# A change to a kernel

A Trainium2 kernel in raw Bass. Each change is traced through the code before it is run; then its result is given, and at the end why.

## The inputs

From the reference program:

~~~python
D_MODEL = 1024
BATCH = 1
SEQ = 512
DEPTH = 1
GRID_W = 64
CTX_LEN = 256
N_MIXERS = 2
N_CONV_LAYERS = (DEPTH + N_MIXERS - 1) // N_MIXERS
N_DELTA_LAYERS = DEPTH // N_MIXERS
CONV_WIDTH = 31
DN_HEADS = 8
DN_HEAD_DIM = D_MODEL // DN_HEADS
DN_SHORT_CONV = 5
DN_CHUNK = 64
N_DIRS = 2
DN_QKV = 3 * D_MODEL
DN_IN = 4 * D_MODEL + 2 * N_DIRS * DN_HEADS
FFN_HIDDEN = 4 * D_MODEL
EPS = 1e-6
DEPTH_2 = 2
N_DIFF_HEADS = 6
DIFF_HEAD_DIM = 64
DIFF_V_DIM = 2 * DIFF_HEAD_DIM
N_FOURIER_GROUPS = 4
FOURIER_GROUP_DIM = 64
ATTN_QK_W = N_DIFF_HEADS * 2 * DIFF_HEAD_DIM
ATTN_V_W = N_DIFF_HEADS * DIFF_V_DIM
FOURIER_W = N_FOURIER_GROUPS * FOURIER_GROUP_DIM
EVEN_IN_W = 2 * ATTN_QK_W + ATTN_V_W + FOURIER_W
EVEN_MIX_W = ATTN_V_W + FOURIER_W
CONV_K = 3
N_EXPERTS = 16
EC_CAPACITY_FACTOR = 2
D_EXPERT = 1024
ROPE_BASE = 10000.0
Q_BLOCK = 128
N_EVEN = (DEPTH_2 + 1) // 2
N_ODD = DEPTH_2 // 2
_drawn_inputs = setup_inputs
def setup_inputs(seed=0):
    out = dict(first_inputs(seed))
    for name, value in second_inputs(seed + 1).items():
        if name != "x":
            out[name + "_2"] = value
    return out
def setup_inputs(seed=0):
    import zlib
    import numpy as np
    out = dict(_drawn_inputs(seed))
    spreads = {}
    factors = {'norm1_g': 8.0,
     'norm2_g': 4.751,
     'conv_b_pw1': 8.0,
     'conv_b_dw': 6.403,
     'conv_ln_g': 8.0,
     'conv_ln_b': 8.0,
     'conv_b_pw2': 6.919,
     'norm_mix_2': 4.344,
     'norm_ffn_2': 5.709,
     'attn_q_norm_2': 8.0,
     'attn_k_norm_2': 8.0,
     'lam_q2_2': 3.125,
     'lam_k2_2': 2.686,
     'attn_subln_2': 8.0}
    for name, (base, spread) in spreads.items():
        noise = np.random.default_rng([zlib.crc32(name.encode()), seed]).standard_normal(out[name].shape)
        drawn = base * np.exp(spread * noise) if base else spread * noise
        out[name] = __import__('jax').numpy.asarray(drawn.astype(out[name].dtype))
    for name, factor in factors.items():
        out[name] = (out[name] * factor).astype(out[name].dtype)
    return out
~~~

## The kernel

This version passes the check below. Parts that the changes do not touch are left out, as marked.

~~~python
from contextlib import ExitStack
import numpy as np
import concourse.bass as bass
from concourse import mybir
F32 = mybir.dt.float32
ALU = mybir.AluOpType
ACT = mybir.ActivationFunctionType
AX = mybir.AxisListType
P = 128
D = 1024
DT = D // P
N = 512
# ... lines 13 to 24 left out
HEADS = 6
HD = 64
QKW = HEADS * 2 * HD
# ... lines 28 to 38 left out
RING = 6
# ... lines 40 to 100 left out
def block_kernel(nc, A, out):
# ... lines 102 to 199 left out
    SECOND = len(stream)
# ... lines 201 to 220 left out
    with ExitStack() as ctx:
        def sb(name, shape, dt=F32):
            return ctx.enter_context(nc.sbuf_tensor(name, shape, dt))
        S = {}
# ... lines 225 to 227 left out
        psum = ctx.enter_context(nc.psum_tensor("psum", [P, 8, 512], F32))
# ... lines 229 to 246 left out
        eps = sb("eps", [P, 1])
# ... lines 248 to 255 left out
        small = sb("small", [P, 32])
# ... lines 257 to 311 left out
        qT = carve(ring, 0, HEADS, N)
        kT = carve(ring, HEADS * N, HEADS, NK)
# ... lines 314 to 322 left out
        aT = carve(arena, 4608, HEADS, N)
        o_ms = carve(arena, 8960, HEADS * P)
        o_inv = carve(arena, 9728, HEADS * P)
        o_parts = ((0, HEADS - 1), (HEADS - 1, HEADS))
        sum_sq = ntok[:, 16:40]
# ... lines 328 to 349 left out
        for name in (
# ... lines 351 to 360 left out
            "scores", "score_half", "neg_max", "probs", "sum_sq", "attn_ready", "attn_turned", "aT_sb", "pv_done", "o_in", "o_stat", "o_ms",
# ... lines 362 to 376 left out
        def score_set(b):
            return psum[:, 3 * b:3 * b + 3, :].rearrange("p a b -> p (a b)").rearrange("p (c k) -> p c k", c=2)
# ... lines 379 to 410 left out
        def _(sp):
# ... lines 412 to 421 left out
            def load_experts(layer):
# ... lines 423 to 426 left out
                if layer == 0:
                    sp.wait_ge(S["pv_done"], 2 * HEADS)
                s0 = 0 if layer == 0 else SECOND % RING
                gate, up, down = (A[f"moe_w_{x}_2"][layer].rearrange("e (h p k) n -> e p h (k n)", h=2, p=P)
                                  for x in ("gate", "up", "down"))
                with sp.Fori(0, PAIRS) as i:
# ... lines 433 to 436 left out
                    for m, (w, half, name, value) in enumerate(plan):
                        sp.wait_ge(S[name], value)
                        for e in range(2):
                            slot = (s0 + 2 * m + e) % RING
# ... lines 441 to 488 left out
        def _(pool):
            link_n = [0]
            def link(ins):
                link_n[0] += 1
                ins.then_inc(S["pool_link"], 1)
                pool.wait_ge(S["pool_link"], link_n[0])
            pool.memset(cpad[:, :, :], 0.0).then_inc(S["pads_zero"], 1)
            pool.memset(eps[:, :], EPS).then_inc(S["pads_zero"], 1)
            pool.memset(one[:, :], 1.0).then_inc(S["pads_zero"], 1)
            pool.memset(arena[:, 0:2 * UREP], 0.0).then_inc(S["pads_zero"], 1)
            def mod_bias(rnd):
# ... lines 500 to 503 left out
                for m, v in enumerate(slots):
# ... lines 505 to 507 left out
                    else:
                        link(ins)
                pool.wait_ge(S["mod_ready"], rnd + 1)
            def sum_squares(n, heads=False):
                for j in range(1, SUMMED[n]):
                    g = DT * n + j - (DT - SUMMED[MIX1] if n > MIX1 else 0)
                    pool.wait_ge(S["sq_ready"], g + 1)
                    if j == 1:
# ... lines 516 to 518 left out
                        if heads:
                            pool.wait_ge(S["o_ready"], HEADS)
# ... lines 521 to 525 left out
            def make_gain(n, v, part, g):
                if made:
                    pool.wait_ge(S["gains"], made[-1])
                link(pool.tensor_scalar(gain1[:, :], modv[:, v, part:part + 8], 1.0, None, ALU.add))
# ... lines 530 to 600 left out
        def _(act):
# ... lines 602 to 617 left out
            def link(ins):
                link_n[0] += 1
                ins.then_inc(S["act_link"], 1)
                act.wait_ge(S["act_link"], link_n[0])
# ... lines 622 to 628 left out
            def root(n, width=N):
# ... lines 630 to 632 left out
                act.activation(rms[:, 0:width], psum[:, STAT, 0:width], ACT.Sqrt, bias=eps[:, 0:1])\
# ... lines 634 to 638 left out
            def token_root(n):
# ... lines 640 to 643 left out
                act.activation(n_tok[:, 0, :], psum[:, STAT, 0:NT], ACT.Sqrt, bias=eps[:, 0:1])\
# ... lines 645 to 741 left out
            def hid_square(dst, src, freed=None):
                ins = act.activation(dst, src, ACT.Relu)
                if freed is None:
                    link(ins)
# ... lines 746 to 779 left out
                elif not weighted:
                    ins = act.activation(dst.rearrange("p (i n) -> p i n", i=2), src, ACT.Square)
                else:
                    for i in range(2):
                        ins = act.activation(dst[:, H * i:H * i + H], src[:, i, :], ACT.Square,
                                             scale=vecT[:, COL["final_g"] + tile + i:COL["final_g"] + tile + i + 1])
                ins.then_inc(S["x_sq"], 1)
            act.wait_ge(*emptied(T_W2[1])(3))
            for tile in range(4):
                for c in range(2):
                    x_square(x_sq[2 * tile - 2 + c] if tile else x_sum[c], tile, 0, 1, c)
            act.wait_ge(S["ctx_in"], 16)
            act.wait_ge(S["tile_done"], T_W1[1] + 16)
            for t in range(CT):
                ins = act.activation(hT[:, 2 * t:2 * t + 2, :], ctx_tok[:, t, :].rearrange("p (a b) -> p a b", a=2), ACT.Square,
                                     accum_out=c_ms[:, t:t + 1])
            ins.then_inc(S["c_ms"], 1)
            act.wait_ge(S["c_ms"], 1)
            act.activation(c_rms, c_ms, ACT.Sqrt, scale=1.0 / D, bias=eps[:, 0:1]).then_inc(S["c_rms"], 1)
            act.wait_ge(S["x_mlp"], 2 * 3 + 1)
            act.wait_ge(S["x_sq_used"], 2)
            for c in range(2):
                x_square(x_sq[c], 6, H, 2, c)
            act.wait_ge(*emptied(T_W2[1])(5))
            act.wait_ge(S["x_sq_used"], 4)
            for c in range(2):
                x_square(x_sq[2 + c], 4, 0, 2, c)
            act.wait_ge(S["x_mlp"], 2 * 3 + 2)
            act.wait_ge(S["x_sq_used"], 6)
            x_square(x_sq[4], 6, 0, 2, 0)
            act.wait_ge(*emptied(T_W2[1])(7))
            x_square(x_sq[5], 4, H, 2, 0)
            act.wait_ge(S["x_ms_sb"], 2)
            act.activation(x_rms, x_ms, ACT.Sqrt).then_inc(S["x_rms"], 1)
            shift(MIX0, hT, modv[:, 1, 0:8])
            for m in range(4):
                act.wait_ge(S["tile_done"], T_C + m + 1)
                if m == 0:
                    act.wait_ge(S["gains"], 9)
                for i in range(2):
                    j = 2 * m + i
                    ins = act.activation(hcT[:, j, :], psum[:, (T_C + m) % 6, NC * i:NC * i + NC], ACT.Identity,
                                         scale=gain[:, 3, j:j + 1], bias=modv[:, 2, j:j + 1])
                ins.then_inc(FREE["act"], 1)
            act.wait_ge(S["lam_sum"], 2)
            act.activation(lam[:, 2:4], lam[:, 0:2], ACT.Exp).then_inc(S["lam_exp"], 1)
            def unit_in(u):
                kind, i, t = units[u]
                w = NC if kind == "c" else N
                act.wait_ge(S["tile_done"], t + 1)
                if u >= 4:
                    act.wait_ge(S["qk_done"], u - 3)
                if u >= 2:
                    act.wait_ge(S["qk_stat"], u - 1)
                act.activation(qs[:, u % 4, 0:w], psum[:, t % 6, 0:w], ACT.Copy).then_inc(S["qk_in"], 1)
                act.activation(sq[:, u % 2, 0:w], psum[:, t % 6, 0:w], ACT.Square).then_inc(FREE["act"], 1)
            def unit_root(u):
                w = NC if units[u][0] == "c" else N
                act.wait_ge(S["qk_stat"], u + 1)
                if u:
                    act.wait_ge(S["qk_normed"], u)
                act.activation(rms[:, 0:w], psum[:, STAT, 0:w], ACT.Sqrt, bias=eps[:, 0:1]).then_inc(S["qk_rms"], 1)
            u = 0
            for b, kind, i, t in in_tiles:
                if kind in "qkc":
                    unit_in(u)
                    if u:
                        unit_root(u - 1)
                    u += 1
                elif kind in "vw":
                    if u == len(units):
                        unit_root(u - 1)
                        u += 1
                    act.wait_ge(S["tile_done"], t + 1)
                    if kind == "v":
                        dst, src = vtok[:, i, 0:N], psum[:, t % 6, :]
                    else:
                        dst, src = vtok[:, i, N:QKW], psum[:, t % 6, 0:QKW - N]
                    act.activation(dst, src, ACT.Copy).then_inc(FREE["act"], 1)
            def exps(it):
                b = it % 2
                if it >= 2:
                    act.wait_ge(S["attn_ready"], it - 1)
                act.wait_ge(S["neg_max"], it + 1)
                for m in range(2):
                    act.activation(prob[:, 2 * b + m, :], score_set(b)[:, m, :], ACT.Exp,
                                   bias=small[:, 28 + 2 * b + m:29 + 2 * b + m],
                                   accum_out=small[:, 4 + 2 * b + m:5 + 2 * b + m]).then_inc(S["probs"], 1)
            def turn_in(it, part):
                act.wait_ge(S["attn_turned"], 2 * it + 1 + part)
                at = (it % 4) * P
                if part == 0:
                    if it >= 4:
                        act.wait_ge(S["pv_done"], it // 2 - 1)
                    src = psum[:, 6, :].rearrange("p (a b) -> p a b", a=4)
                    act.activation(aT[:, 0:4, at:at + P], src, ACT.Copy).then_inc(S["aT_sb"], 1)
                else:
                    src = (psum[:, 7, 256:512] if it % 2 else psum[:, 6, 0:256]).rearrange("p (a b) -> p a b", a=2)
                    act.activation(aT[:, 4:6, at:at + P], src, ACT.Copy).then_inc(S["aT_sb"], 1)
            def values_out(p):
                h, half = divmod(p, 2)
                act.wait_ge(S["pv_done"], p + 1)
                act.activation(hT[:, h, 256 * half:256 * half + 256], psum[:, 7, 0:256], ACT.Copy).then_inc(S["o_in"], 1)
                act.activation(sq[:, 0, 0:256], psum[:, 7, 0:256], ACT.Square).then_inc(S["o_in"], 1)
            def square_mean(p):
                act.wait_ge(S["o_stat"], p + 1)
                act.activation(o_ms[:, 64 * p:64 * p + 64], psum[:, 7, 0:64], ACT.Copy).then_inc(S["o_ms"], 1)
            def heads_root(part):
                lo, hi = o_parts[part]
                act.wait_ge(S["o_ms"], 2 * hi)
                act.activation(o_ms[:, P * lo:P * hi], o_ms[:, P * lo:P * hi], ACT.Sqrt)\
                    .then_inc(S["o_rms"], 1)
            exps(0)
            for it in range(4 * HEADS):
                if it + 1 < 4 * HEADS:
                    exps(it + 1)
                if it == 4 * HEADS - 2:
                    heads_root(0)
                turn_in(it, 0)
                if it >= 2 and it % 2 == 0:
                    values_out(it // 2 - 1)
                turn_in(it, 1)
                if it >= 2 and it % 2:
                    square_mean(it // 2 - 1)
            values_out(2 * HEADS - 1)
            square_mean(2 * HEADS - 1)
            heads_root(1)
            def logit_parts(layer):
                act.wait_ge(S["logit_parts"], layer + 1)
                act.activation(tmp[:, 0, :], psum[:, MISC, :], ACT.Copy).then_inc(S["logit_parts_sb"], 1)
            squares(FFN0, xT, emptied(T_WO), js=range(DT - 1))
            logit_parts(0)
            squares(FFN0, xT, emptied(T_WO), js=[DT - 1])
            def softmax(layer):
                act.wait_ge(S["sq_used"], DT * ROUTED[layer] + DT - (DT - SUMMED[MIX1] if layer else 0))
                act.activation(tok[:, 0, :], psum[:, STAT, 0:NT], ACT.Sqrt, bias=eps[:, 0:1]).then_inc(S["rms_ready"], 1)
                act.activation(tok[:, 2, 0:1], one[:, 0:1], ACT.Exp)
                for m, t in enumerate(T_H[layer]):
                    if m == 2:
                        act.wait_ge(S["logits_ready"], layer + 1)
                        act.activation(aff[:, :, :], logits[:, :, :], ACT.Exp).then_inc(S["soft_exp"], 1)
                    half, tt = divmod(m, NT)
                    act.wait_ge(S["tile_done"], t + 1)
                    act.activation(quarters(h_tok[:, tt, half * N:(half + 1) * N]),
                                   psum[:, t % 6, :].rearrange("s (p k) -> s p k", k=4), ACT.Copy)\
                        .then_inc(FREE["act"], 1)
            def experts(layer):
                def xs_half(n):
                    act.wait_ge(S["gathered"], 2 * n + 1)
                    for fj in range(4):
                        ins = act.activation(xsT[:, fj, :], psum[:, 6, fj * P:(fj + 1) * P], ACT.Identity,
                                             bias=affine_rows[:, 2 * layer + 1, 0, fj:fj + 1],
                                             scale=affine_rows[:, 2 * layer, 0, fj:fj + 1])
                    ins.then_inc(S["xs_act"], 1)
                def silus(n):
                    act.wait_ge(S["a_ready"], 2 * n + 1)
                    for half in range(2):
                        act.wait_ge(S["gate_done"], 2 * n + 1 + half)
                        act.activation(sil[:, half, :], psum[:, half, :], ACT.Silu).then_inc(S["sil_ready"], 1)
                def turned(n):
                    act.wait_ge(S["aT_done"], 2 * n + 1)
                    act.activation(aeT[:, 0:4, :], psum[:, 0, :].rearrange("p (a b) -> p a b", a=4), ACT.Copy)\
                        .then_inc(S["aT_act"], 1)
                def gsel_turned(n):
                    act.wait_ge(S["gselT_done"], n + 2)
                    act.activation(gselT, psum[:, 6, :], ACT.Copy).then_inc(S["gselT_sb"], 1)
# ... lines 946 to 986 left out
        def _(pe):
# ... lines 988 to 1046 left out
            def raw_logits(layer, js):
                if js[0] == 0:
                    pe.wait_ge(S["router_gain"], layer + 1)
                    if layer == 0:
                        pe.wait_ge(S["o_ready"], HEADS)
# ... lines 1052 to 1349 left out
                pe.matmul(psum[:, MISC, :], const("rope"), qs[:, u % 4, :], start=True, stop=True)\
                    .then_inc(S["qk_rot"], 1)
            u = 0
            first = True
            for b, kind, i, t in in_tiles:
                begin(t)
                w = arrived(pe, B_IN[b])
                if kind in "qkf":
                    col = {"q": i * P, "k": QKW + i * P, "f": 2 * QKW + QKW + i * P}[kind] - b * N
                    ins = dense(t, w, col, lambda k: hT[:, k, :], DT, ready=("h_ready", 8 * BIASED[MIX0]) if first else None)
                    first = False
                elif kind == "c":
                    pe.wait_ge(*emptied(T_C)(3))
                    ins = dense(t, w, QKW + i * P - b * N, lambda k: hcT[:, k, :], DT, width=NC)
                else:
                    width = N if kind == "v" else QKW - N
                    for k in range(DT):
                        src = hT[:, k, i * P:(i + 1) * P] if i < NT else hcT[:, k, (i - NT) * P:(i - NT + 1) * P]
                        ins = pe.matmul(psum[:, t % 6, 0:width], src, w[:, k, 0:width], start=k == 0, stop=k == DT - 1)
                ins.then_inc(S["tile_done"], 1)
                if kind in "qkc":
                    if u >= 1:
                        unit_stat(u - 1)
                    if u >= 2:
                        unit_rotate(u - 2)
                    u += 1
                elif kind == "v" and i < 2:
                    if i == 0:
                        unit_stat(u - 1)
                        unit_rotate(u - 2)
                    else:
                        unit_rotate(u - 1)
                elif kind == "v" and i == 2:
                    pe.wait_ge(S["qk_rms"], len(units))
                    x_widen(1)
            for t in range(NT):
                begin(T_F1 + t)
                pe.wait_ge(*emptied(in_tiles[-1][3])(0))
                for ft in range(2):
                    ins = pe.matmul(psum[:, (T_F1 + t) % 6, 256 * ft:256 * ft + 256], fT[:, ft, t * P:(t + 1) * P],
                                    const("dft_d"), start=ft == 0, stop=ft == 1, skip_group_check=True)
                ins.then_inc(S["tile_done"], 1)
            pe.wait_ge(S["qk_done"], len(units))
            router_shift(0)
            w = arrived(pe, B_CS)
            for ft in range(2):
                begin(T_F2 + ft)
                pe.wait_ge(*emptied(T_F1)(3))
                for m in range(2 * NT):
                    t, part = m % NT, m // NT
                    ins = pe.matmul(psum[:, (T_F2 + ft) % 6, :], dft1[:, t, 256 * ft + P * part:256 * ft + P * part + P],
                                    w[:, m, :], start=m == 0, stop=m == 2 * NT - 1)
                ins.then_inc(S["tile_done"], 1)
            for e in ("act", "dve"):
                pe.wait_ge(FREE[e], [v for x, v in tile_free[:T_F2 + 2] if x == e][-1])
            pe.wait_ge(S["shift_sb"], 1)
            pe.wait_ge(S["qk_done"], len(units))
            def scores(it):
                h, m = divmod(it, 4)
                if it >= 2:
                    pe.wait_ge(S["probs"], 2 * it - 2)
                banks = score_banks(it % 2)
                for c, lo, hi, bank, at in ((0, N, NK, 1, 0), (1, NC, NK, 2, 0), (0, 0, N, 0, 0), (1, 0, NC, 1, 256)):
                    if at:
                        pe.wait_ge(S["score_half"], it + 1)
                    ins = pe.matmul(psum[:, banks + bank, at:at + hi - lo], qT[64 * c:64 * c + 64, h, m * P:(m + 1) * P],
                                    kT[64 * c:64 * c + 64, h, lo:hi], start=True, stop=True, skip_group_check=True)
                    if bank == 1:
                        ins.then_inc(S["scores" if at else "score_half"], 1)
            def attn_turn(it, part):
                if part == 0:
                    pe.wait_ge(S["attn_ready"], it + 1)
                    if it:
                        pe.wait_ge(S["aT_sb"], 2 * it - 1 + it % 2)
                elif it % 2 == 0:
                    pe.wait_ge(S["aT_sb"], 2 * it + 1)
                elif it > 1:
                    pe.wait_ge(S["o_in"], it - 1)
                for k in ((0, 1, 2, 3), (4, 5))[part]:
                    at = (k % 4) * P + (256 if part and it % 2 else 0)
# ... lines 1430 to 1445 stand in the diff
                for q in range(4):
                    it = 2 * p + q // 2
                    at = psum[32 * q:32 * q + 32, 7, 0:64]
                    pe.matmul(at, const("ones_v")[:, 0:32], sq[:, 0, 64 * q:64 * q + 64], start=True, stop=False,
                              skip_group_check=True)
                    ins = pe.matmul(at, sum_sq[:, it:it + 1].to_broadcast([P, 32]), ident[:, 64 * (q % 2):64 * (q % 2) + 64],
                                    start=False, stop=True, skip_group_check=True)
                ins.then_inc(S["o_stat"], 1)
            def widen(h):
                pe.wait_ge(S["o_inv"], 1 if h < o_parts[0][1] else 2)
                if h < 2:
                    pe.wait_ge(S["aT_sb"], 8 * HEADS)
                    pe.wait_ge(S["o_ms"], 2 * HEADS)
                else:
                    pe.wait_ge(S["o_ready"], h - 1)
                for half in range(2):
                    for q in range(4):
                        at = P * h + 64 * half
                        ins = pe.matmul(psum[:, 6 + h % 2, 256 * half + 64 * q:256 * half + 64 * q + 64],
                                        ident[:, 32 * q:32 * q + 1].to_broadcast([P, P]), o_inv[:, at:at + 64],
                                        start=True, stop=True, skip_group_check=True)
                ins.then_inc(S["o_wide"], 1)
            def project(j, ks):
                t = T_WO + j
                w = arrived(pe, B_WO[j // 4])
                for k in ks:
                    if j == 0 and k < HEADS:
                        pe.wait_ge(S["o_ready"], k + 1)
                    ins = pe.matmul(psum[:, t % 6, :], w[:, k, (j % 4) * P:(j % 4 + 1) * P], hT[:, k, :],
                                    start=k == HEADS, stop=k == HEADS - 1, skip_group_check=True)
                if ks[-1] == HEADS - 1:
                    ins.then_inc(S["tile_done"], 1)
            scores(0)
            scores(1)
# ... lines 1480 to 1493 stand in the diff
            project(1, (6, 7))
            widen(0)
            widen(1)
            for j in range(2, 6):
                project(j, (6, 7))
                widen(j)
            for j in range(DT):
                if j >= 6:
                    begin(T_WO + j)
                    project(j, (6, 7, 0, 1, 2, 3, 4, 5))
                else:
                    project(j, (0, 1, 2, 3, 4, 5))
                if j == 5:
                    raw_logits(0, (0, 1, 2, 3))
            raw_logits(0, (4, 5, 6))
            token_stat(FFN0, 0)
            join_logits(0, 0)
            join_logits(0, 1)
            token_stat(FFN0, 1)
            def route(layer):
                for m in range(8):
                    if m == 2:
                        turn_tile(T_AFF[layer], [(aff[:, tt, :], P) for tt in range(NT)],
                                  ready=(S["aff_ready"], layer + 1))
                    half, tt = divmod(m, NT)
                    turn_tile(T_H[layer][m], [(xT[:, 4 * half + j, tt * P:(tt + 1) * P], P) for j in range(4)])
                if layer == 0:
                    router_shift(1)
                pe.wait_ge(S["pos_ready"], layer + 1)
                begin(T_POS[layer])
                for m in range(NT):
                    ins = pe.transpose(psum[:, T_POS[layer] % 6, m * E:(m + 1) * E], left[:, m * P:(m + 1) * P],
                                       ident[0:E, 0:E])
                ins.then_inc(S["tile_done"], 1)
            def experts(layer):
                s0 = 0 if layer == 0 else SECOND % RING
                t = T_POS[layer]
                for e in ("act", "dve"):
                    pe.wait_ge(FREE[e], [v for x, v in tile_free[:t + 1] if x == e][-1])
                def products(i, bank, m, src, name):
                    for h in range(2):
                        ws = []
                        for e in range(2):
                            slot = (s0 + 2 * (m + h) + e) % RING
                            before = MOE_LOADS[layer][slot]
                            pe.wait_ge(landed[slot], 32 * i + 16 * (before + (2 * (m + h) + e) // RING + 1))
                            ws.append(carve(ring, slot * BLK, 4, D))
                        for nh in range(2):
                            for k in range(4):
                                for e, w in enumerate(ws):
                                    ins = pe.matmul(psum[64 * e:64 * e + 64, bank + nh, :],
                                                    src[:, 4 * h + k, 64 * e:64 * e + 64],
                                                    w[:, k, nh * N:(nh + 1) * N], start=h == 0 and k == 0,
                                                    stop=h == 1 and k == 3, skip_group_check=True)
                            if h == 1:
                                ins.then_inc(S[name + "_done"], 1)
                        if h == 0:
                            ins.then_inc(S[name + "_half"], 1)
                def gather(n, half):
                    pe.wait_ge(S["sel_ready"], n + 1)
                    pe.wait_ge(S["acc_added"], 8 * n + 1 if n is first else 8 * n - 7)
                    for fj in range(4 * half, 4 * half + 4):
                        for tt in range(NT):
                            ins = pe.matmul(psum[:, 6 + half, (fj % 4) * P:(fj % 4 + 1) * P],
                                            h_tok[:, tt, fj * P:(fj + 1) * P],
                                            sel[:, tt, :, :].rearrange("p a b -> p (a b)"),
                                            start=tt == 0, stop=tt == NT - 1)
                    ins.then_inc(S["gathered"], 1)
                def gate(i, n):
                    pe.wait_ge(S["xs_act"], n + 1)
                    pe.wait_ge(S["xs_dve"], n + 1)
                    products(i, 0, 0, xsT, "gate")
                def turn_half(n, half):
                    pe.wait_ge(S["a_ready"], 2 * n + 2 + half)
                    for j in range(4):
                        ins = pe.transpose(psum[:, half, j * P:(j + 1) * P], act_e[:, half, j * P:(j + 1) * P], ident)
                    ins.then_inc(S["aT_done"], 1)
                def turn_gsel(n):
                    pe.wait_ge(S["gsel_ready"], n + 1)
                    for tt in range(NT):
# ... lines 1574 to 1678 left out
        def _(dve):
            link_n = [0]
            def link(ins):
                link_n[0] += 1
                ins.then_inc(S["dve_link"], 1)
                dve.wait_ge(S["dve_link"], link_n[0])
            def scale(n, src, dst, gains, width=N, made=0):
# ... lines 1686 to 1688 left out
                link(dve.reciprocal(rstd[:, 0:width], rms[:, 0:width]))
# ... lines 1690 to 1740 left out
            link(dve.tensor_scalar(gqk[:, 2:3], vecT[:, COL["subln"]:COL["subln"] + 1], 1.0 - LAM_INIT, None, ALU.mult))
# ... lines 1742 to 1756 left out
            def own_conv(j):
                m = DVE_CONV.index(j)
                dve.wait_ge(*emptied(T_PW1[j])(1))
                link(dve.tensor_tensor(upad[:, :, PAD:PAD + SEG],
# ... lines 1761 to 1763 left out
                for k in range(TAPS):
# ... lines 1765 to 1770 left out
                    else:
                        ins = dve.scalar_tensor_tensor(out=acc, in0=u, scalar=w, in1=acc, op0=ALU.mult, op1=ALU.add)
                        if k < TAPS - 1:
                            link(ins)
                ins.then_inc(S["conv_done"], 1)
            dve.wait_ge(S["tile_done"], T_TAPS + 1)
            for g in range(2, 6):
                w = VEC_ROWS[g]
                ins = dve.tensor_copy(vecT[:, g * P:g * P + w], psum[:, T_TAPS % 6, (g - 2) * P:(g - 2) * P + w])
                if g < 5:
                    link(ins)
            ins.then_inc(FREE["dve"], 1)
            dve.wait_ge(*emptied(T_TAPS)(0))
            link(dve.memset(upad[:, :, 0:PAD], 0.0))
            link(dve.memset(upad[:, :, PAD + SEG:UPAD], 0.0))
# ... lines 1786 to 1812 left out
            def mod_step(x):
# ... lines 1814 to 1820 left out
                if k == 0:
# ... lines 1822 to 1825 left out
                    link(dve.tensor_scalar(acc, w, c, None, ALU.mult))
                    return
                ins = dve.scalar_tensor_tensor(out=acc, in0=w, scalar=c, in1=acc, op0=ALU.mult, op1=ALU.add)
                if k < 7:
                    link(ins)
# ... lines 1831 to 1851 left out
            def gated_to_x(value, at, lo, incs=(None, None)):
                for i in range(2):
# ... lines 1854 to 1858 left out
                    elif i:
                        link(ins)
# ... lines 1861 to 1956 left out
                    for t_ in range(CT):
                        dve.tensor_scalar(ctx_tok[:, t_, :], ctx_tok[:, t_, :], c_inv[:, t_:t_ + 1], None, ALU.mult)\
                            .then_inc(S["ctx_scaled"], 1)
                if (half, nh) != (1, 1):
                    w_sums_13(b + 2)
                    dve.wait_ge(S["mlp_part"], part + 5)
                    w_sums_2(b + 2)
                    if nh:
                        w_sums_4(b + 2)
                dve.wait_ge(S["tile_done"], t + 4)
                gated_to_x(bank_pair(t + 3), 4 * nh, H, (None, FREE["dve"]))
            for half in range(2):
                for v in range(4):
                    w1_outputs(half, v)
                for nh in range(2):
                    w2_outputs(half, nh)
            means = psum[:, STAT, 0:2 * NT].rearrange("p (t c) -> p c t", c=2)
            dve.wait_ge(S["x_ms"], 1)
            dve.tensor_scalar(x_ms[:, 1, :], means[:, 0, :], EPS, None, ALU.add).then_inc(S["x_ms_sb"], 1)
            dve.wait_ge(S["x_ms_sb"], 1)
            dve.scalar_tensor_tensor(out=x_ms[:, 0, :], in0=x_ms[:, 1, :], scalar=eps[:, 0:1], in1=means[:, 1, :],
                                     op0=ALU.mult, op1=ALU.add).then_inc(S["x_ms_sb"], 1)
            dve.wait_ge(S["x_rms"], 1)
            dve.reciprocal(x_inv, x_rms).then_inc(S["x_inv"], 1)
            dve.wait_ge(S["gains"], 9)
            dve.wait_ge(S["x_wide"], 1)
            for j in range(DT):
                dve.scalar_tensor_tensor(out=hT[:, j, :], in0=xT[:, j, :], scalar=gain[:, 2, j:j + 1], in1=psum[:, MISC, :],
                                         op0=ALU.mult, op1=ALU.mult).then_inc(S["scaled"], 1)
            dve.wait_ge(S["lam_exp"], 1)
            link(dve.tensor_tensor(lam[:, 4:5], lam[:, 3:4], lam[:, 2:3], ALU.subtract))
            link(dve.tensor_scalar(lam[:, 5:6], lam[:, 4:5], -LAM_INIT, None, ALU.add))
            def unit_norm(u):
                kind, i, t = units[u]
                w = NC if kind == "c" else N
                dve.wait_ge(S["qk_rms"], u + 1)
                link(dve.reciprocal(rstd[:, 0:w], rms[:, 0:w]))
                g = gqk[:, 0:1] if kind == "q" else gqk[:, 1:2]
                dst = kT[:, i, N:NK] if kind == "c" else qs[:, u % 4, :]
                dve.scalar_tensor_tensor(out=dst, in0=qs[:, u % 4, 0:w], scalar=g, in1=rstd[:, 0:w], op0=ALU.mult,
                                         op1=ALU.mult).then_inc(S["qk_normed"], 1)
                dve.wait_ge(S["qk_normed"], u + 1)
            rot = [0]
            dve.wait_ge(S["rope_in"], 16)
            def unit_done(u):
                kind, i, t = units[u]
                if kind == "c":
                    dve.nop().then_inc(S["qk_done"], 1)
                    return
                dst = qT[:, i, :] if kind == "q" else kT[:, i, 0:N]
                b = rot[0] % 2
                rot[0] += 1
                dve.tensor_tensor(t_cos[:, b, :], qs[:, u % 4, :], cos, ALU.mult)
                dve.wait_ge(S["qk_rot"], rot[0])
                link(dve.tensor_tensor(t_sin[:, b, :], psum[:, MISC, :], sin, ALU.mult))
                dve.tensor_tensor(dst, t_cos[:, b, :], t_sin[:, b, :], ALU.add).then_inc(S["qk_done"], 1)
                dve.wait_ge(S["qk_done"], u + 1)
            for u in range(len(units) + 1):
                if u < len(units):
                    unit_norm(u)
                if u >= 1:
                    unit_done(u - 1)
            dve.wait_ge(S["x_wide"], 2)
            for j in range(DT):
                dve.scalar_tensor_tensor(out=xT[:, j, :], in0=xT[:, j, :], scalar=vecT[:, COL["final_g"] + j:COL["final_g"] + j + 1],
                                         in1=psum[:, STAT, :], op0=ALU.mult, op1=ALU.mult).then_inc(S["x_scaled"], 1)
            dve.wait_ge(S["x_scaled"], DT)
            for b, kind, i, t in in_tiles:
                if kind == "f":
                    dve.wait_ge(S["tile_done"], t + 1)
                    dve.tensor_copy(fT[:, i, :], psum[:, t % 6, :]).then_inc(FREE["dve"], 1)
            for t in range(NT):
                dve.wait_ge(S["tile_done"], T_F1 + t + 1)
                dve.tensor_copy(dft1[:, t, :], psum[:, (T_F1 + t) % 6, :]).then_inc(FREE["dve"], 1)
            for ft in range(2):
                dve.wait_ge(S["tile_done"], T_F2 + ft + 1)
                dve.tensor_copy(hT[:, HEADS + ft, :], psum[:, (T_F2 + ft) % 6, :]).then_inc(FREE["dve"], 1)
                if ft == 0:
                    dve.wait_ge(S["router_shift"], 1)
                    dve.tensor_copy(rw_shift[:, 0, :], psum[:, MISC, 0:E]).then_inc(S["shift_sb"], 1)
# ... lines 2037 to 2046 stand in the diff
                b = it % 2
                dve.wait_ge(S["probs"], 2 * it + 2)
                s0, s1 = (small[:, 4 + 2 * b + m:5 + 2 * b + m] for m in range(2))
# ... lines 2050 to 2058 stand in the diff
            def invert_roots(part):
                lo, hi = o_parts[part]
                dve.wait_ge(S["o_rms"], part + 1)
                dve.reciprocal(o_inv[:, P * lo:P * hi], o_ms[:, P * lo:P * hi]).then_inc(S["o_inv"], 1)
            def head_norm(h):
                dve.wait_ge(S["o_wide"], h + 1)
                dve.scalar_tensor_tensor(out=hT[:, h, :], in0=hT[:, h, :], scalar=gqk[:, 2:3], in1=psum[:, 6 + h % 2, :],
                                         op0=ALU.mult, op1=ALU.mult).then_inc(S["o_ready"], 1)
            softmax_max(0)
            for it in range(4 * HEADS):
                if it + 1 < 4 * HEADS:
                    softmax_max(it + 1)
                combine(it)
            invert_roots(0)
            invert_roots(1)
            for h in range(HEADS):
                head_norm(h)
            for j in range(DT):
                add_to_x(T_WO + j, modv[:, 1, 16:24], j)
            def route_all(layer):
                lt = logits[:, :, :]
                def wide(ap):
                    return ap.unsqueeze(2).to_broadcast([P, NT, E])
                ps = psum[:, T_LG[layer] % 6, 0:NT * E].rearrange("p (a b) -> p a b", a=NT)
                dve.wait_ge(S["rms_ready"], ROUTED[layer] + 1)
                link(dve.reciprocal(tok[:, 1, :], tok[:, 0, :]))
                dve.wait_ge(S["tile_done"], T_LG[layer] + 1)
                dve.tensor_tensor(lt, ps, wide(tok[:, 1, :]), ALU.mult).then_inc(FREE["dve"], 1)
                dve.wait_ge(*emptied(T_LG[layer])(0))
                link(dve.tensor_tensor(lt, lt, rw_shift[:, layer, :].unsqueeze(1).to_broadcast([P, NT, E]), ALU.add))
                link(dve.tensor_reduce(small[:, 16:20], lt, AX.X, ALU.max))
                dve.tensor_tensor(lt, lt, wide(small[:, 16:20]), ALU.subtract).then_inc(S["logits_ready"], 1)
                dve.wait_ge(S["soft_exp"], layer + 1)
                link(dve.tensor_reduce(small[:, 20:24], aff[:, :, :], AX.X, ALU.add))
                link(dve.reciprocal(small[:, 24:28], small[:, 20:24]))
                dve.tensor_tensor(aff[:, :, :], aff[:, :, :], wide(small[:, 24:28]), ALU.mult)\
                    .then_inc(S["aff_ready"], 1)
                t = T_AFF[layer]
                dve.wait_ge(S["tile_done"], t + 1)
                dve.tensor_copy(left[:, :], psum[0:E, t % 6, :]).then_inc(FREE["dve"], 1)
                dve.wait_ge(*emptied(t)(0))
                for r in range(CAP // 8):
                    link(dve.max(top8[:, :], left[:, :]))
                    link(dve.match_replace(left[:, :], top8[:, :], left[:, :], -1.0))
                link(dve.tensor_scalar(affT[:, :], left[:, :], 0.0, None, ALU.is_lt))
                link(dve.tensor_tensor_scan(lgT[:, :], one[0:E, :].to_broadcast([E, N]), affT[:, :], 0.0, ALU.mult,
                                            ALU.add))
                dve.tensor_tensor(left[:, :], lgT[:, :], affT[:, :], ALU.mult).then_inc(S["pos_ready"], 1)
                if layer == 0:
                    dve.wait_ge(S["router_shift"], 2)
                    dve.tensor_copy(rw_shift[:, 1, :], psum[:, MISC, E:2 * E]).then_inc(S["shift_sb"], 1)
                    dve.tensor_copy(affine_rows[:, :, :, :].rearrange("p v h k -> p k v h"),
                                    psum[:, MISC, 2 * E:4 * E].rearrange("p (k v h) -> p k v h", k=4, v=4)).then_inc(S["shift_sb"], 1)
                    dve.wait_ge(S["shift_sb"], 3)
                t = T_POS[layer]
                dve.wait_ge(S["tile_done"], t + 1)
                dve.tensor_copy(pos[:, :, :], psum[:, t % 6, 0:NT * E].rearrange("p (a b) -> p a b", a=NT))\
                    .then_inc(FREE["dve"], 1)
                dve.wait_ge(*emptied(t)(0))
            def experts(layer):
                iota = const("iota").unsqueeze(1).unsqueeze(1).to_broadcast([P, NT, 2, CAP])
                def each(src, i):
                    return src[:, :, bass.ds(2 * i, 2)].unsqueeze(3).to_broadcast([P, NT, 2, CAP])
                scales = tok[:, 1, :].unsqueeze(2).unsqueeze(3).to_broadcast([P, NT, 2, CAP])
                def select(i, n):
                    dve.wait_ge(S["gathered"], 2 * n)
                    dve.wait_ge(S["gsel_ready"], n)
                    dve.tensor_tensor(hot, iota, each(pos, i), ALU.is_equal).then_inc(S["hot_ready"], 1)
                    dve.wait_ge(S["hot_ready"], n + 1)
                    dve.tensor_tensor(sel, hot, scales, ALU.mult).then_inc(S["sel_ready"], 1)
                def weigh(i, n):
                    dve.wait_ge(S["gselT_done"], n + 1)
                    dve.tensor_tensor(gsel, hot, each(aff, i), ALU.mult).then_inc(S["gsel_ready"], 1)
                def xs_half(n):
                    dve.wait_ge(S["gathered"], 2 * n + 2)
                    for fj in range(4):
                        ins = dve.tensor_scalar(xsT[:, 4 + fj, :], psum[:, 7, fj * P:(fj + 1) * P],
                                                affine_rows[:, 2 * layer, 1, fj:fj + 1],
                                                affine_rows[:, 2 * layer + 1, 1, fj:fj + 1], ALU.mult, ALU.add)
                    ins.then_inc(S["xs_dve"], 1)
                def gated(n):
                    for half in range(2):
                        dve.wait_ge(S["up_done"], 2 * n + 2 + half)
# ... lines 2142 to 2211 left out
            def shortconv(half):
                for i in range(4):
                    acc = mixed[:, 4 * half + i, :]
                    for k in range(3):
                        at = COL["w_conv3"] + 8 * k + 4 * half + i
                        w, z = vecT[:, at:at + 1], zpad[:, i, k:k + N]
                        if k == 0:
                            link(dve.tensor_scalar(acc, z, w, None, ALU.mult))
                        else:
                            link(dve.scalar_tensor_tensor(out=acc, in0=z, scalar=w, in1=acc, op0=ALU.mult, op1=ALU.add))
            def unit_out(u):
# ... lines 2223 to 2238 left out
                if part != 1:
                    link(fold(z22, u3_sb))
# ... lines 2241 to 2248 left out
                if part != 1:
                    dve.wait_ge(FREE["dve"], tile_free[t + 2][1])
                    link(fold(z21, u3_sb))
# ... lines 2252 to 2254 left out
                if part != 1:
# ... lines 2256 to 2259 left out
                    else:
                        link(ins)
# ... lines 2262 to 2266 left out
            link(dve.memset(zpad[:, :, 0:1], 0.0))
            link(dve.memset(zpad[:, :, N + 1:N + 2], 0.0))
# ... lines 2269 to 2302 left out
~~~

## The check

Each version is built for the chip and then run in the instruction-level simulator with its race detector on. The run must end, and the outputs must be finite and agree with the reference within bounds. A version can fail by a data race, a semaphore race, a deadlock, NaN or inf, wrong values, a read of memory that it has not written, or a refusal by the build. The simulator fills memory that was never written with NaN and refuses most reads of bytes that still belong to an earlier tile.

## Change 1, to the kernel above

~~~diff
--- before.py
+++ after.py
@@ -1430,16 +1430,17 @@
                     ins = pe.transpose(psum[:, 7 if part and it % 2 else 6, at:at + P],
                                        attn[:, it % 2, k * P:(k + 1) * P], ident)
                 ins.then_inc(S["attn_turned"], 1)
-            def values(p):
+            def values(p, ks):
                 h, half = divmod(p, 2)
-                pe.wait_ge(S["aT_sb"], 4 * p + 4)
-                if p:
+                pe.wait_ge(S["aT_sb"], 4 * p + (4 if ks[-1] >= 4 else 3))
+                if p and ks[0] == 0:
                     pe.wait_ge(S["o_ms"], p)
-                for k in range(6):
+                for k in ks:
                     ins = pe.matmul(psum[:, 7, 0:256], vtok[:, k, h * P:(h + 1) * P],
                                     aT[:, k, 256 * half:256 * half + 256], start=k == 0, stop=k == 5,
                                     skip_group_check=True)
-                ins.then_inc(S["pv_done"], 1)
+                if ks[-1] == 5:
+                    ins.then_inc(S["pv_done"], 1)
             def values_stat(p):
                 pe.wait_ge(S["o_in"], 2 * p + 2)
                 pe.wait_ge(S["sum_sq"], 2 * p + 2)
@@ -1480,14 +1481,16 @@
             for it in range(4 * HEADS):
                 if it + 2 < 4 * HEADS:
                     scores(it + 2)
+                if it >= 2 and it % 2 == 0:
+                    values(it // 2 - 1, (0, 1, 2))
                 attn_turn(it, 0)
                 if it >= 2:
                     if it % 2 == 0:
-                        values(it // 2 - 1)
+                        values(it // 2 - 1, (3, 4, 5))
                     else:
                         values_stat(it // 2 - 1)
                 attn_turn(it, 1)
-            values(2 * HEADS - 1)
+            values(2 * HEADS - 1, range(6))
             pe.wait_ge(S["probs"], 8 * HEADS)
             project(0, (6, 7))
             values_stat(2 * HEADS - 1)
@@ -2037,10 +2040,9 @@
             def softmax_max(it):
                 b = it % 2
                 dve.wait_ge(S["scores"], it + 1)
-                link(dve.tensor_reduce(small[:, 0:2], score_set(b), AX.X, ALU.max))
                 if it >= 2:
                     dve.wait_ge(S["probs"], 2 * it - 2)
-                dve.tensor_scalar(small[:, 28 + 2 * b:30 + 2 * b], small[:, 0:2], -1.0, None, ALU.mult)\
+                dve.tensor_reduce(small[:, 28 + 2 * b:30 + 2 * b], score_set(b), AX.X, ALU.max, negate=True)\
                     .then_inc(S["neg_max"], 1)
                 dve.wait_ge(S["neg_max"], it + 1)
             def combine(it):
@@ -2050,9 +2052,9 @@
                 r1, w = (small[:, 8 + 4 * b + m:9 + 4 * b + m] for m in range(2))
                 link(dve.reciprocal(r1, s1))
                 link(dve.tensor_scalar(w, r1, s0, lam[:, 5:6], ALU.mult, ALU.mult))
-                dve.tensor_scalar(sum_sq[:, it:it + 1], s0, s0, eps[:, 0:1], ALU.mult, ALU.mult).then_inc(S["sum_sq"], 1)
                 if it >= 2:
                     dve.wait_ge(S["attn_turned"], 2 * it - 2)
+                dve.tensor_scalar(sum_sq[:, it:it + 1], s0, s0, eps[:, 0:1], ALU.mult, ALU.mult).then_inc(S["sum_sq"], 1)
                 dve.scalar_tensor_tensor(out=attn[:, b, :], in0=prob[:, 2 * b + 1, :], scalar=w, in1=prob[:, 2 * b, :],
                                          op0=ALU.mult, op1=ALU.add)\
                     .then_inc(S["attn_ready"], 1)
~~~

### Trace

**Step 1. The hunks.**
- Hunk 1: `values(p, ks)` takes a list of k blocks. The `aT_sb` wait becomes `4 * p + (4 if ks[-1] >= 4 else 3)`, the `o_ms` wait is kept only with `ks[0] == 0`, and `pv_done` is incremented only when `ks[-1] == 5`. It touches `vtok`, `aT` and PSUM bank 7, columns 0:256.
- Hunk 2: in the main PE loop, blocks (0, 1, 2) go before `attn_turn(it, 0)` and (3, 4, 5) after it. The final call uses `range(6)`.
- Hunk 3: `softmax_max` drops the reduce into `small[:, 0:2]`. It reduces with `negate=True` straight into `small[:, 28 + 2 * b:30 + 2 * b]`, after the `probs` wait.
- Hunk 4: in `combine`, the `sum_sq` write moves behind the `attn_turned` wait.

**Step 2. What the aT_sb counts mean.** ACT runs `turn_in(it, 0)` and then `turn_in(it, 1)`, each adding one. After `turn_in(2p+1, 0)` the count is 2(2p+1)+1 = 4p+3, and after `turn_in(2p+1, 1)` it is 4p+4. Part 0 writes `aT[:, 0:4, ...]`. Blocks 0, 1 and 2 for half p % 2 need part 0 of its 2p and 2p+1, so 4p+3 is enough for the `aT` data. Blocks 3, 4 and 5 wait for 4p+4, which covers `aT[:, 4:6]`. For p = 0 the values are 3 and 4; for p = 5, 23 and 24; for the last call p = 11, `range(6)[-1]` is 5, giving 48. The data reads are covered.

**Step 3. Does the split break the accumulation group?** `start=k == 0` is in the first call and `stop=k == 5` in the second. Between them PE runs `attn_turn(it, 0)` with `it` even, whose target is `psum[:, 7 if part and it % 2 else 6, ...]`, hence bank 6. The Trainium skill's PSUM page confines a clear of has_written bits to the bank written, so bank 7 keeps its bits. The transposes that do write bank 7 are part 1 of an odd `it`, before the first half or after the whole group on the same queue. The sum survives.

**Step 4. Who else is in bank 7 when the first half starts?** Dropping the wait from 4p+4 to 4p+3 no longer covers `turn_in(2p+1, 1)`. Its source with odd `it` is `psum[:, 7, 256:512]`. So ACT may be reading bank 7 columns 256:512 while PE writes bank 7 columns 0:256, both over all 128 partitions. The bytes differ, but the PSUM page says that a TensorE write and a ScalarE read of one bank and quadrant collide, disjoint columns included, and that guarding must go by bank and quadrant.

**Step 5. Does another wait order the two, for p ≥ 1?** Take p = 1, it = 4: `pe.wait_ge(S["o_ms"], 1)`. That increment comes from `square_mean(0)`, which ACT issues at it = 3 after `turn_in(3, 1)`. The page calls ACT a strict FIFO, and `square_mean` follows the read on that queue. For p = 5, it = 12, `square_mean(4)` at it = 11 follows `turn_in(11, 1)` likewise. So later trips have the `o_ms` edge to stand on.

**Step 6. The first trip, p = 0, it = 2.** `if p and ks[0] == 0` is false, so there is no `o_ms` wait. The remaining PE waits are:
- `scores(4)`: `probs` ≥ 6, met by `exps(2)`. ACT at it = 1 runs `exps(2)`, then `turn_in(1, 0)`, then `turn_in(1, 1)`, so this precedes the read.
- `score_half` ≥ 5, which PE itself increments.
- `values(0, (0, 1, 2))`: `aT_sb` ≥ 3, met by `turn_in(1, 0)`.

None follows completion of `turn_in(1, 1)`. In the other direction, that read waits for `attn_turned` ≥ 4, which PE posts at `attn_turn(1, 1)`, before `values(0, ...)`. So the read can start before, during or after the first three matmuls. Before the change, `aT_sb` ≥ 4 closed exactly this pair. The fp32 products of `scores(4)` may delay PE enough that the read ends first in time, but that is no ordering. The suspicion stands as an unordered PE write against an ACT read in bank 7.

**Step 7. Deadlock from the earlier call?** For p = 1, the first half needs `aT_sb` 7 and `o_ms` 1. `turn_in(3, 0)` needs `attn_turned` 7, posted by PE at it = 3; `square_mean(0)` needs `o_stat` 1, posted by `values_stat(0)` at it = 3. `turn_in(3, 0)` follows `exps(4)`, which needs `neg_max` 5 from `scores(4)`, issued at it = 2. All lie earlier in PE's stream. `aT` reuse still goes by `pv_done`, now posted after block 5, so `turn_in(4, 0)` waiting for 1 is sound.

**Step 8. The reduce.** `score_set(b)` is [P, 2, 768], one PSUM input; the output is [P, 2] fp32 in SBUF, legal for VectorE. Is the destination still read? `exps(it-2)` reads it as bias, and `probs` ≥ 2·it−2 comes first: it = 2 waits for 2, both activations of `exps(0)`. `scores(it)` waits for the same count, so this adds no cycle. Whether `negate=True` negates the result rather than the input the Trainium skill does not say; by its name and placement a negated maximum is meant, and the bias needs that. The removed `small[:, 0:2]` has no reader in the printed lines.

**Step 9. The moved sum_sq.** It reads `s0` and `eps` and writes `sum_sq[:, it]`. `exps(it+2)` overwrites `s0` only after `attn_ready` it+1, posted by the next DVE instruction in the same queue; for it = 0 and 1 the two were already adjacent. `values_stat(0)` needs `sum_sq` 2 at PE it = 3, and `combine(1)` has no `attn_turned` wait. For it = 11 the wait is 20, posted by `attn_turn(9, 1)`, earlier than any need. `w` was linked, so `attn` reads it settled. No fault here.

**Step 10. Weighing.** The single finding is bank 7 at p = 0: `values(0, (0, 1, 2))` against the read in `turn_in(1, 1)`, with `aT_sb` ≥ 3 one count short and the `o_ms` wait skipped. The doubt is whether the detector counts same-bank accesses to disjoint columns when the simulated times do not overlap. The reduce flag is a smaller doubt. A data race by PSUM bank conflict is the expected first failure.

Verdict before the run: it fails with a data race (chance of passing: 30 in 100).

### Result

The version failed with a data race.

~~~text
PsumBankConflict: PSUM bank conflict (core 0): PE WRITE(psum) and the earlier Activation READ(psum) both use PSUM bank 7, partitions 0-31, and nothing orders them: the earlier instruction is Activation instruction #360 and engine PE is only synchronized with Activation instructions through #359.
Prior Instruction I-1294 : ACT Activation wait:S[attn_turned]>=4 out=[dt.float32@arena_set+6784:[[12288, 128], [512, 2], [1, 128]]] in=[dt.float32@psum_set+3840:[[4096, 128], [1, 256]], 0, 1, 0] func=ActivationFunctionType.Copy  update:S[aT_sb]++1
Current Instruction I-4282 :  PE Matmult wait:S[aT_sb]>=3 out=[dt.float32@psum_set+3584:[[4096, 128], [1, 256]]] in=[dt.float32@arena_set+4608:[[12288, 128], [1, 256]], dt.float32@ring_set+8192:[[24576, 128], [1, 128]]] start_tensor_calc=True stop_tensor_calc=False tile_size=(128, 128) tile_position=(0, 0) 
~~~

## Trying a fix

Step 6 found this fault. Activation #360, I-1294, is the bank 7 read in `turn_in(1, 1)`, waiting for `attn_turned` 4. I-4282 is the first matmul of `values(0, (0, 1, 2))`; its `aT_sb` wait stops at 3, hence #359. Trip `p` = 0 must wait for 4.

~~~diff
--- before.py
+++ after.py
@@ -1433,5 +1433,5 @@
             def values(p, ks):
                 h, half = divmod(p, 2)
-                pe.wait_ge(S["aT_sb"], 4 * p + (4 if ks[-1] >= 4 else 3))
+                pe.wait_ge(S["aT_sb"], 4 * p + (3 if p and ks[-1] < 4 else 4))
                 if p and ks[0] == 0:
                     pe.wait_ge(S["o_ms"], p)
~~~

At `p` = 0 both halves now wait for 4, the increment of the conflicting read. Later first halves keep 4p+3 and are ordered by `o_ms` ≥ p, which follows `turn_in(2p+1, 1)` on ACT. The stronger wait closes no cycle: `turn_in(1, 1)` needs `attn_turned` 4, which PE posts at it = 1, before the call. The remaining risk is a hidden fault, chiefly the values produced by `negate=True`; the moved `sum_sq` write looks sound. Chance of passing: 88 in 100.

The patched version passed the check.

The pass confirms that a wait for 4 at `p` = 0 cures the race and that `o_ms` orders the later first halves; the patched version was not run on a chip. Given up is only a start of the first half at `p` = 0 before the read in `turn_in(1, 1)` has ended; that half still stands ahead of `attn_turn(2, 0)` on PE. For later `p`, `o_ms` ≥ p already implies `aT_sb` ≥ 4p+4, so the lower count gains nothing there; the split itself stays. The `negate=True` and `sum_sq` hunks were not tested alone.

## Why change 1 failed

The deciding rule comes from the Trainium skill's PSUM page: two engines are kept apart by bank and quadrant, and disjoint columns do not help. Before the change, the count 4p+4 ordered these accesses on every trip, although it was there for the `aT` data.

The page measures such overlaps on a chip as `PSUM_COLLISION`, with readers mostly getting wrong data. Whether these two accesses would overlap in time there was not run.

The trace in hindsight. Steps 4 and 6 decided it, and both hold: the lowered count stopped covering the read, and the first trip had no other wait to stand on.

The failing run settles step 10's doubt: the check counts disjoint columns of one bank when nothing orders the accesses. The patched version keeps 4p+3 for the first halves from p = 1 to p = 10 and passes, which bears out step 5's `o_ms` ordering. It also keeps the `negate=True` reduce, so step 8's reading of the flag holds under the check, and the moved `sum_sq` write of step 9 raised no fault.

To carry over. When a split accumulation lowers a semaphore count because its first half needs less data, check what else the old count ordered, above all another engine's read of the same PSUM bank and quadrant, on the first trip where conditional waits are skipped.
